# A change to a kernel

A Trainium2 kernel in raw Bass. Each change is traced through the code before it is run; then its result is given, and at the end why.

## The inputs

From the reference program:

~~~python
D_MODEL = 2048
BATCH = 1
SEQ = 256
DEPTH = 2
PLE_DIM = 256
POOL_EXPAND = 2
E_POOL = POOL_EXPAND * D_MODEL
POOL_WINDOWS = (2, 4, 8, 16)
N_POOL_GROUPS = len(POOL_WINDOWS)
G_POOL = E_POOL // N_POOL_GROUPS
N_HEADS = D_MODEL // 128
Q_RANK = 512
KV_RANK = 512
NOPE_DIM = 128
ROPE_DIM = 64
V_DIM = 128
QK_DIM = NOPE_DIM + ROPE_DIM
E_MLA = N_HEADS * V_DIM
ROPE_THETA = 10000.0
Q_BLOCK = 128
SM_SCALE = QK_DIM ** -0.5
NEG_INF = -1e30
EPS = 1e-6
N_POOL_LAYERS = (DEPTH + 1) // 2
N_MLA_LAYERS = DEPTH // 2
MLA_IN_DIM = Q_RANK + KV_RANK + ROPE_DIM + E_MLA
DEPTH_2 = 1
MEM_LEN = 256
HEAD_DIM = 64
A_WIDTH = 3 * D_MODEL // 8
A_HEADS = A_WIDTH // HEAD_DIM
A_PATTERNS = ((128, 1), (512, 4), (2048, 16))
B_WIDTH = D_MODEL // 4
B_HEADS = B_WIDTH // HEAD_DIM
BLOCK_Q = 128
C_HEADS = 4
C_VW = 3 * D_MODEL // 8
C_DV = C_VW // C_HEADS
C_DK = C_DV // 2
C_KW = C_HEADS * C_DK
C_GATE_RANK = 16
C_GATE_TAU = 16.0
C_CHUNK = 64
MIX_WIDTH = A_WIDTH + B_WIDTH + C_VW
def setup_inputs(seed=0):
    out = dict(first_inputs(seed))
    for name, value in second_inputs(seed + 1).items():
        if name != "x":
            out[name + "_2"] = value
    return out
def setup_inputs(seed=0):
    import zlib
    import numpy as np
    out = dict(_drawn_inputs(seed))
    spreads = {}
    factors = {'pool_scale': 2.949,
     'mla_q_norm': 4.87,
     'mla_kv_norm': 3.716,
     'ple_norm': 8.0,
     'mem_norm_2': 8.0,
     'f_bias_2': 64.0,
     'c_gate_b_2': 7.554,
     'c_norm_2': 5.779,
     'norm_cross_2': 8.0,
     'conv_b_2': 38.233,
     'norm_ffn_2': 8.0}
    for name, (base, spread) in spreads.items():
        noise = np.random.default_rng([zlib.crc32(name.encode()), seed]).standard_normal(out[name].shape)
        drawn = base * np.exp(spread * noise) if base else spread * noise
        out[name] = __import__('jax').numpy.asarray(drawn.astype(out[name].dtype))
    for name, factor in factors.items():
        out[name] = (out[name] * factor).astype(out[name].dtype)
    return out
~~~

## The kernel

This version passes the check below. Parts that the changes do not touch are left out, as marked.

~~~python
import math
from contextlib import ExitStack, contextmanager
import numpy as np
import concourse.bass as bass
from concourse import mybir
F32, F32R, I32 = mybir.dt.float32, mybir.dt.float32r, mybir.dt.int32
ACT = mybir.ActivationFunctionType
ALU = mybir.AluOpType
AXX = mybir.AxisListType.X
D = 2048
T = 256
KT = D // 128
NCH = D // 512
# ... lines 14 to 20 left out
A_H, B_H, C_H, C_DK, C_DV = 12, 8, 4, 96, 192
# ... lines 22 to 33 left out
MASKED = -1e30
RAW, RING, LEAD = 8, 4, 3
LINEARS = [("pool", 160, 24), ("pool_out", 64, 4), ("proj0", 4, 4), ("gate0", 32, 4), ("mla_in", 49, 7), ("uq", 12, 6),
# ... lines 37 to 39 left out
CHUNKS_END = {n: sum(c for _, _, c in LINEARS[:k + 1]) for k, (n, _, _) in enumerate(LINEARS)}
TOTAL_UNITS = UNITS_END["down"]
GAIN_TILES = [
    [("pre0", 16), ("pre1", 16), ("ple0", 16), ("ple1", 16), ("pool_scale", 32), ("q_norm", 4), ("kv_norm", 4), ("mix", 16)],
    [("cross", 16), ("ffn", 16), ("mem", 16), ("conv_b", 43)],
    [("conv_w0", 43), ("conv_w1", 43)],
    [("conv_w2", 43)],
]
GAIN = {name: 128 * t + sum(n for _, n in tile[:k]) for t, tile in enumerate(GAIN_TILES) for k, (name, _) in enumerate(tile)}
def shape_constants():
    s, t = np.arange(128)[:, None], np.arange(256)[None, :]
    ident = np.eye(128, dtype=np.float32)
# ... lines 52 to 59 left out
    causal = np.where(s + 128 - t >= 0, 0.0, MASKED).astype(np.float32)
# ... lines 61 to 90 left out
    def at(self, name, k=0):
        v = self.n.get(name, 0) + k
        return self.reg * self.per[name] + v if self.reg is not None and self.per.get(name) else v
    def add(self, name, k=1):
        self.n[name] = self.n.get(name, 0) + k
    @contextmanager
    def loop(self, reg, turns, **per):
        begin = dict(self.n)
        self.reg, self.per = reg, per
        yield
        got = {k: v - begin.get(k, 0) for k, v in self.n.items() if v != begin.get(k, 0)}
        assert got == {k: v for k, v in per.items() if v}, f"loop counts {got}, said {per}"
        for k, v in got.items():
            self.n[k] = begin.get(k, 0) + turns * v
        self.reg, self.per = None, {}
def units_of(nkt, width=512):
# ... lines 107 to 110 left out
def build(nc, a, out):
# ... lines 112 to 114 left out
    def S(name):
        if name not in sems:
            sems[name] = ctx.enter_context(nc.semaphore(name))
        return sems[name]
    base = (nc.sbuf_base + 63) // 64 * 64
    limit = nc.sbuf_usable_end
    def at(name, off, shape, dt=F32):
        size = int(np.prod(shape[1:])) * 4
        assert base + off + size <= limit, (name, base + off + size - limit)
        return nc.alloc_sbuf_tensor_at(name, shape, dt, offset=base + off)[:]
# ... lines 125 to 133 left out
    ident = fixed("identity", [128, 128])
    gain = fixed("gain_columns", [128, 512])
    causal = fixed("causal_mask", [128, 256])
    junk = fixed("junk", [128, 512])
    sums = fixed("square_sums", [128, 16, 2, 4])
    ms = fixed("mean_square", [128, 16, 2])
    rt = fixed("root", [128, 16, 2])
    rstd = fixed("rstd", [128, 16, 2])
# ... lines 142 to 144 left out
    def arena(name, off, shape, dt=F32):
        return at(name, A0 + off, shape, dt)
    xh = arena("x_hi", 0, [128, KT, T], F32R)
    xl = arena("x_lo", 16384, [128, KT, T], F32R)
    rows = arena("gain_rows", 32768, [128, 4, 128])
# ... lines 150 to 158 left out
    outt = arena("mixer_out", 65536, [128, 2, D])
# ... lines 160 to 168 stand in the diff
    gm = arena("mla_gate", 42496, [128, 2, D])
# ... lines 170 to 179 left out
    posi = arena("positions", 112640, [128, 2], I32)
    posf = arena("positions_f", 112672, [128, 2])
    freqs = arena("rope_freq", 112704, [128, 32])
# ... lines 183 to 190 left out
    LG_ = [arena(f"logits{j}", 7680 * j + 5632, [128, 512]) for j in range(4)]
# ... lines 192 to 195 left out
    KVM = 115456 - 512
    memt = arena("mem_tokens", 32768, [128, 2, D])
    kvm = arena("mem_kv", KVM, [128, 2, 1024])
    z = arena("z", 32768, [128, 2, Z_W])
    relb = arena("rel_bias", 82112, [128, A_H, T])
    mix = arena("mixed", 94400, [128, 2, D])
# ... lines 202 to 228 left out
    osq = arena("gla_squares", 32768 + 4 * Z_W, [128, 2, C_H, C_DV])
# ... lines 230 to 238 stand in the diff
    fout = arena("final_out", 8192, [128, 2, D])
    ps = ctx.enter_context(nc.psum_tensor("ps", [128, 8, 512], F32))[:]
    def MM(s, tt):
        return ps[:, 2 * s + tt, :]
    def TB(b):
        return ps[:, 4 + b, :]
# ... lines 245 to 257 left out
    def tokens(ap):
        return ap.rearrange("(t p) n -> p t n", p=128)
    UNITS_POOL = 4 * 8 + 2 * 4
    WB = len(WINDOWS)
    def products(eng, linear, more=0):
        eng.wait_ge(S("w_used"), UNITS_END[linear] + RING + more)
    def evacuated(eng, linear):
# ... lines 265 to 270 stand in the diff
    def gated(eng, n, chunks=4):
        eng.wait_ge(S("gated"), 2 + 4 * n + chunks)
# ... lines 273 to 278 stand in the diff
        t = Tally()
        def unit(src, kts, width):
            slot = t.n.get("unit", 0) % RAW
            sp.wait_ge(S("w_lo"), t.at("unit", 1))
            if t.reg is not None:
                sp.sem_inc(S("units_begun"), 1)
            n = len(kts) * width
            dst = raw[:, slot, 0:n].rearrange("p (k n) -> p k n", n=width)
            sp.dma_start(dst, src).then_inc(S(f"raw_full{slot}"), 16)
            t.add("unit")
        def chunk(w, nkt, col, width=512):
            for kts in units_of(nkt, width):
# ... lines 291 to 313 stand in the diff
                    chunk(w_pool, KT, g * 1024 + (half * E_POOL + c * 512))
# ... lines 315 to 318 left out
        with sp.Fori(0, 2) as g, t.loop(g, 2, unit=32):
            for c in range(2):
                chunk(w_pout, 32, g * 1024 + c * 512)
        def columns(w, col=0):
            with sp.Fori(0, 2) as g, t.loop(g, 2, unit=16):
                for c in range(2):
                    chunk(w, KT, g * 1024 + (c * 512 + col))
        def layer_end(n):
            for c in range(NCH):
                chunk(w_proj[n], 2, c * 512)
            columns(w_gate[n])
# ... lines 330 to 336 left out
        with sp.Fori(0, 2) as g, t.loop(g, 2, unit=8):
# ... lines 338 to 343 left out
        with sp.Fori(0, 6) as g, t.loop(g, 6, unit=16):
# ... lines 345 to 351 left out
        with sp.Fori(0, 10) as g, t.loop(g, 10, unit=16):
# ... lines 353 to 364 left out
    def _(pe):
        t = Tally()
        pe.sem_inc(S("w_used"), RING)
# ... lines 368 to 373 left out
        def to_bank(src, f0, tiles=2):
            b = take_bank()
            for k in range(tiles):
                for tt in range(2):
                    f = f0 + k * 128
                    last = pe.transpose(TB(b)[:, k * 256 + tt * 128:k * 256 + tt * 128 + 128], src[:, tt, f:f + 128], ident)
            last.then_inc(S("t_full"), 1)
        def xpose(src, nkt, ready=None):
            for g in range(nkt // 2):
                if ready:
                    ready(g)
                to_bank(src, g * 256)
        def last_banks(n):
            total = t.n["bank"]
            def ready(k):
                if k % 2 == 0:
                    g = total - n + k // 2
                    pe.wait_ge(S(f"t_free{g % 4}"), g // 4 + 2)
            return ready
        def chunk(xhi, xlo, nkt, width=512, ready=None):
# ... lines 394 to 396 left out
            for kts in units:
# ... lines 398 to 410 left out
                last.then_inc(S("w_used"), 1)
                t.add("unit")
# ... lines 413 to 424 stand in the diff
            last = pe.transpose(TB(b)[:, n * 128:n * 128 + r], rows[0:r, n, :], ident[0:r, 0:r])
        last.then_inc(S("t_full"), 1)
        pe.wait_ge(S("h_in"), 32)
        xpose(h, KT)
        pe.wait_ge(S("band_in"), 16)
        ready = last_banks(8)
        with pe.Fori(0, WB) as g, t.loop(g, WB, unit=UNITS_POOL, chunk=6, set0=3, set1=3, bank=8, bank0=2, bank1=2,
                                         bank2=2, bank3=2):
# ... lines 433 to 448 left out
            for b in range(4):
                pe.wait_ge(S(f"t_free{b}"), t.at(f"bank{b}", 1))
            before = []
# ... lines 452 to 454 left out
            for c in range(2):
# ... lines 456 to 476 stand in the diff
        for tt in range(2):
            last = pe.transpose(TB(b)[0:64, tt * 128:tt * 128 + 128], kpe[:, tt, :], ident)
        last.then_inc(S("t_full"), 1)
# ... lines 480 to 485 left out
        with pe.Fori(0, 2) as g, t.loop(g, 2, unit=8, chunk=4, set0=2, set1=2):
            for c in range(4):
                chunk(klh, kll, 4, ready=ready_kv if c == 0 else None)
        def attention(name, heads, d, dv, v_src, keys0=128, pe_part=False, forget=False):
# ... lines 490 to 531 left out
                t.add("at", 4)
# ... lines 533 to 549 stand in the diff
        b = take_bank()
        pe.matmul(TB(b)[0:A_H, 0:384], reltab, relone, start=True, stop=True).then_inc(S("t_full"), 1)
        b = take_bank()
        for tt in range(2):
            last = pe.transpose(TB(b)[0:16, tt * 128:tt * 128 + 128], z[:, tt, Z_GL:Z_GL + 16], ident)
        last.then_inc(S("t_full"), 1)
        banks_read(pe, t)
        for tt in range(2):
# ... lines 558 to 589 left out
        for tt in range(2):
# ... lines 591 to 608 left out
        for hd in range(C_H):
            v0, v1 = (z[:, tt, Z_VC + hd * C_DV:Z_VC + (hd + 1) * C_DV] for tt in range(2))
            pe.matmul(ps[:, hd, 0:C_DV], gat[:, 0, hd, :], v0, start=True, stop=True)
            pe.matmul(ps[:, hd, C_DV:2 * C_DV], gat[:, 2, hd, :], v0, start=True, stop=False)
# ... lines 613 to 644 stand in the diff
    @block.scalar
    def _(act):
        t = Tally()
        def hi(k):
            for _ in range(k):
                u = t.n.get("unit", 0)
                if t.reg is not None or u < TOTAL_UNITS:
                    slot = u % RAW
                    full = 16 * (u // RAW + 1)
                    act.wait_ge(S(f"raw_full{slot}"), t.reg * (t.per["unit"] * 16 // RAW) + full if t.reg is not None else full)
                    act.wait_ge(S("w_used"), t.at("unit", 1))
                    act.activation(w_hi[:, u % RING, :], raw[:, slot, :], ACT.Copy).then_inc(S("w_hi"), 1)
                t.add("unit")
        def chunk(units):
            hi(units)
            s = t.n.get("chunk", 0) % 2
            t.add("chunk")
            act.wait_ge(S("w_used"), t.at("unit", RING - LEAD))
            return s
        def skip(units):
            hi(units)
            t.add("chunk")
        def xpose_hi(dst, nkt, g0=None):
            for g in range(nkt // 2):
                act.wait_ge(S("t_full"), t.at("bank", 1))
                bank = TB(t.n["bank"] % 4)
                if g0 is None:
                    last = act.activation(dst[:, 2 * g:2 * g + 2, :].rearrange("p k n -> p (k n)"), bank, ACT.Copy)
                else:
                    for k in range(2):
                        last = act.activation(dst[:, 2 * g + k, :], bank[:, k * 256:k * 256 + 256], ACT.Copy,
                                              scale=gain[:, g0 + 2 * g + k:g0 + 2 * g + k + 1])
                last.then_inc(S("x_hi"), 1)
                t.add("bank")
        def square(src, dst, scale=1.0):
            if t.n.get("junk"):
                act.wait_ge(S("junk_written"), t.at("junk"))
            act.activation(junk, src, ACT.Square, scale=scale, accum_out=dst).then_inc(S("junk_written"), 1)
            t.add("junk")
        def squares(src, slot):
            for tt in range(2):
                for c in range(NCH):
# ... lines 687 to 692 stand in the diff
        def read_out(s, dst, func=ACT.Copy, scale=None, width=512):
# ... lines 694 to 700 stand in the diff
            last = act.activation(gain[:, n * 128:n * 128 + r], TB(0)[:, n * 128:n * 128 + r], ACT.Copy)
        last.then_inc(S("t_free0"), 1)
# ... lines 703 to 710 stand in the diff
        act.wait_ge(S("rstd0"), 1)
        with act.Fori(0, WB) as g, t.loop(g, WB, unit=UNITS_POOL, chunk=6, bank=8):
# ... lines 713 to 720 left out
            for c in range(2):
                for k2 in range(2):
                    b = t.n["bank"] % 4
                    act.wait_ge(S("t_full"), t.at("bank", 1))
                    for k in range(2):
                        f = c * 4 + 2 * k2 + k
                        last = act.activation(y32[:, bass.ds(g * 8 + f, 1), :].rearrange("p o n -> p (o n)"),
                                              TB(b)[:, k * 256:k * 256 + 256], ACT.Copy,
                                              scale=gain[:, bass.ds(g * 8 + (GAIN["pool_scale"] + f), 1)])
                    last.then_inc(S(f"t_free{b}"), 1)
                    t.add("bank")
        banks_read(act, t)
# ... lines 733 to 768 stand in the diff
        read_out(chunk(1), lambda tt: kpe[:, tt, :], scale=3, width=64)
        with act.Fori(0, 2) as g, t.loop(g, 2, unit=16, chunk=2):
# ... lines 771 to 784 left out
        with act.Fori(0, 2) as g, t.loop(g, 2, unit=8, chunk=4):
            for c in range(4):
                read_out(chunk(2), lambda tt: kv[:, tt, bass.ds(g * 2048 + c * 512, 512)], scale=5)
        def attention(heads, d, keys0=128, pe_part=False):
            nk = keys0 + 256
            with act.Fori(0, heads // 4) as i, t.loop(i, heads // 4, at=4):
# ... lines 791 to 801 left out
                for j in range(4):
                    act.wait_ge(S("at_PT"), t.at("at", 1 + j))
                    act.activation(PTS[j].rearrange("p k n -> p (k n)")[:, 0:nk], TB(j)[:, 0:nk], ACT.Copy).then_inc(S("at_PTE"), 1)
# ... lines 805 to 826 stand in the diff
        act.activation(relrow, TB(b)[0:A_H, 0:384], ACT.Copy).then_inc(S(f"t_free{b}"), 1)
        t.add("bank")
        act.wait_ge(S("ones_set"), 2)
        act.wait_ge(S("t_full"), t.at("bank", 1))
        b = t.n["bank"] % 4
        act.activation(glt[0:16, :], TB(b)[0:16, 0:256], ACT.Copy).then_inc(S(f"t_free{b}"), 1)
# ... lines 833 to 841 left out
        act.activation(la, la, ACT.Exp, scale=-1.0).then_inc(S("gate_exp"), 1)
# ... lines 843 to 876 left out
        for tt in range(2):
# ... lines 878 to 880 left out
# ... lines 881 to 919 stand in the diff
            skip(len(units_of(FKT)))
# ... lines 921 to 924 left out
    def _(dve):
# ... lines 926 to 929 left out
        dve.sem_inc(S("gated"), 2)
        dve.sem_inc(S("at_done"), 4)
        dve.sem_inc(S("at_PTE"), 4)
        def link(ins):
            ins.then_inc(S("dve_chain"), 1)
            t.add("chain")
            dve.wait_ge(S("dve_chain"), t.at("chain"))
        def lo(k):
            for _ in range(k):
                u = t.n.get("unit", 0)
                if t.reg is not None or u < TOTAL_UNITS:
                    dve.wait_ge(S("w_hi"), t.at("unit", 1))
                    dve.tensor_tensor(w_lo[:, u % RING, :], raw[:, u % RAW, :], w_hi[:, u % RING, :].bitcast(F32), ALU.subtract)\
                       .then_inc(S("w_lo"), 1)
                t.add("unit")
        def chunk(units):
            lo(units)
            s = t.n.get("chunk", 0) % 2
            t.add("chunk")
            dve.wait_ge(S("w_used"), t.at("unit", RING - LEAD))
            return s
        def skip(units):
            lo(units)
            t.add("chunk")
        def xpose_lo(dst, hi_part, nkt, g0=None):
            for g in range(nkt // 2):
# ... lines 956 to 961 left out
                else:
                    for k in range(2):
                        c = g0 + 2 * g + k
                        last = dve.scalar_tensor_tensor(dst[:, 2 * g + k, :], TB(b)[:, k * 256:k * 256 + 256], gain[:, c:c + 1],
                                                        hi_part[:, 2 * g + k, :].bitcast(F32), ALU.mult, ALU.subtract)
# ... lines 967 to 972 stand in the diff
        def inverse(slot):
            dve.wait_ge(S(f"root{slot}"), 1)
            dve.reciprocal(rstd[:, slot, :], rt[:, slot, :]).then_inc(S(f"rstd{slot}"), 1)
            dve.wait_ge(S(f"rstd{slot}"), 1)
        def norm(slot, width=D):
# ... lines 978 to 983 stand in the diff
            last = dve.tensor_scalar(ang[:, tt, :], freqs, posf[:, tt:tt + 1], None, ALU.mult)
# ... lines 985 to 992 left out
        link(dve.tensor_scalar(red, red, -2 * math.pi, math.pi / 2, ALU.mult, ALU.add))
# ... lines 994 to 1004 stand in the diff
            xpose_lo(pll, plh, 8)
# ... lines 1006 to 1019 left out
        def columns(turns=2, units=8):
            with dve.Fori(0, turns) as g, t.loop(g, turns, unit=2 * units, chunk=2):
                for c in range(2):
                    skip(units)
        def layer_end(n, slot, mixer):
            evacuated(dve, mixer)
# ... lines 1026 to 1032 stand in the diff
                                                    ALU.mult, ALU.mult)
                link(last)
# ... lines 1035 to 1063 stand in the diff
        evacuated(dve, "mla_in")
# ... lines 1065 to 1076 left out
        last = rope(kpe[:, :, 0:32], kpe[:, :, 32:64], rc_cos, rc_sin, [x[:, :, 0, :] for x in (ra, rb, rc_, rd)])
# ... lines 1078 to 1083 left out
        with dve.Fori(0, 2) as g, t.loop(g, 2, unit=8, chunk=4):
# ... lines 1085 to 1088 left out
        for tt in range(2):
# ... lines 1090 to 1095 left out
        def attention(heads, dv, scale, mask, put, keys0=128):
# ... lines 1097 to 1118 left out
        def gated_into(q, hd, src, r):
            g = gm[:, q, bass.ds(hd * VD, VD)]
# ... lines 1121 to 1138 stand in the diff
        dve.wait_ge(S("hyb_in"), 16 * 7)
        t.add("bank", 2)
        for tt in range(2):
            dve.tensor_tensor(lx[:, tt, C_KW:C_KW + B_H], z[:, tt, Z_FL:Z_FL + B_H], fbias, ALU.add)
        for tt in range(2):
            dve.wait_ge(S("t_full"), t.at("bank", 1))
# ... lines 1145 to 1162 left out
        def attn_part(tt, lv, first=False):
# ... lines 1164 to 1174 left out
        for tt in range(2):
# ... lines 1176 to 1185 left out
        for tt in range(2):
# ... lines 1187 to 1195 left out
        link(dve.tensor_tensor(oc8, oc8, cnb.unsqueeze(1).broadcast_to([128, 8, C_DV]), ALU.mult))
# ... lines 1197 to 1227 stand in the diff
            dve.wait_ge(S("t_full"), t.at("bank", 2))
# ... lines 1229 to 1267 stand in the diff
        dve.wait_ge(S("final_gain_in"), 16)
        for tt in range(2):
# ... lines 1270 to 1272 left out
    def _(pool):
# ... lines 1274 to 1283 left out
                t.add("at", 4)
# ... lines 1285 to 1295 stand in the diff
        products(pool, "z")
# ... lines 1297 to 1343 left out
~~~

## The check

Each version is built for the chip and then run in the instruction-level simulator with its race detector on. The run must end, and the outputs must be finite and agree with the reference within bounds. A version can fail by a data race, a semaphore race, a deadlock, NaN or inf, wrong values, a read of memory that it has not written, or a refusal by the build. The simulator fills memory that was never written with NaN and refuses most reads of bytes that still belong to an earlier tile. The race detector takes semaphore waits and drains, with what follows from them, as order. Queue order serves between TensorE's matmuls and transposes, except in the row-tile case below; on another engine it does not order a compute instruction's write after an earlier compute instruction's read, whatever the distance. It also counts as data races, when nothing orders them, two engines on one PSUM bank and 32-partition quadrant, reads included; two matmuls from different row tiles of one tiling mode into one bank and quadrant; and two Pool instructions in which different Q7 cores both read or both write the same 16 partitions, the cores being counted from each operand's start partition. A wait on an engine's compute instruction covers its earlier compute instructions. Most reads of SBUF or PSUM bytes last written under another tensor's name are refused, padding included.

## Change 1, to the kernel above

~~~diff
--- before.py
+++ after.py
@@ -160,9 +160,9 @@
     proj = arena("ple_proj", 81920, [128, 2, D])
     pgain = arena("post_gain", 98304, [128, D])
     sig = arena("ple_gate", 106496, [128, 2, 2, 512])
-    ptok = arena("ple_tokens", 114688, [128, 2, 256])
-    ph = arena("ple_hi", 116736, [128, 2, T], F32R)
-    pl = arena("ple_lo", 118784, [128, 2, T], F32R)
+    ptok = arena("ple_tokens", 116736, [128, 2, 256])
+    ph = arena("ple_hi", 118784, [128, 2, T], F32R)
+    pl = arena("ple_lo", 120832, [128, 2, T], F32R)
     lat = arena("latents", 32768, [128, 2, 1024])
     kpe = arena("k_pe", 40960, [128, 2, 64])
     kpt = arena("k_pe_T", 41472, [64, T])
@@ -230,9 +230,9 @@
     cqt = arena("cross_q", 32768, [128, 2, 512])
     cot = arena("cross_out", 36864, [128, 2, 512])
     fy = arena("ffn_y", 32768, [128, FKT, T])
-    fgs = arena("ffn_gate", 76800, [128, 2, 512])
-    fvs = arena("ffn_val", 80896, [128, 2, 512])
-    fcv = arena("ffn_conv", 84992, [128, 4, T])
+    fgs = arena("ffn_gate", 108544, [128, 2, 512])
+    fvs = arena("ffn_val", 112640, [128, 2, 512])
+    fcv = arena("ffn_conv", 116736, [128, 4, T])
     fyl = arena("ffn_y_lo", 32768, [128, FKT, T], F32R)
     fyh = arena("ffn_y_hi", 76800, [128, FKT, T], F32R)
     fgain = arena("final_gain", 0, [128, D])
@@ -265,6 +265,9 @@
         for back in (2, 1):
             c = CHUNKS_END[linear] - back
             eng.wait_ge(S(f"mm_free{c % 2}"), c // 2 + 2)
+    def chunk_out(eng, linear, c):
+        n = CHUNKS_END[linear] - 4 + c
+        eng.wait_ge(S(f"mm_free{n % 2}"), n // 2 + 2)
     def banks_read(eng, t):
         for b in range(4):
             eng.wait_ge(S(f"t_free{b}"), (t.n["bank"] - b + 3) // 4 + 1)
@@ -273,6 +276,17 @@
     AT = {"mla": 0, "a": 16, "b": 28, "cross": 36, "end": 40}
     def heads_done(eng, before):
         eng.wait_ge(S("at_done"), AT[before] + 4)
+    vectors = {"pre0": a["pre_norm"][0], "pre1": a["pre_norm"][1], "ple0": a["ple_norm"][0], "ple1": a["ple_norm"][1],
+               "pool_scale": a["pool_scale"][0], "q_norm": a["mla_q_norm"][0], "kv_norm": a["mla_kv_norm"][0],
+               "mix": a["norm_mix_2"][0], "cross": a["norm_cross_2"][0], "ffn": a["norm_ffn_2"][0],
+               "mem": a["mem_norm_2"], "conv_b": a["conv_b_2"][0], "conv_w0": a["conv_w_2"][0, 0],
+               "conv_w1": a["conv_w_2"][0, 1], "conv_w2": a["conv_w_2"][0, 2]}
+    def load_gains(eng, tiles, sem):
+        for n in tiles:
+            at_row = 0
+            for name, r in GAIN_TILES[n]:
+                eng.dma_start(rows[at_row:at_row + r, n, :], vectors[name].rearrange("(r c) -> r c", c=128)).then_inc(S(sem), 16)
+                at_row += r
     block = ctx.enter_context(nc.Block())
     @block.sync
     def _(sp):
@@ -291,23 +305,9 @@
                 unit(w[:, kts[0]:kts[-1] + 1, bass.ds(col, width)], kts, width)
         def load(dst, src, sem):
             sp.dma_start(dst, src).then_inc(S(sem), 16)
-        load(ident, a["c_ident"], "ident_in")
         for tt in range(2):
             load(h[:, tt, :], a["x"][0, tt * 128:(tt + 1) * 128, :], "h_in")
-        vectors = {"pre0": a["pre_norm"][0], "pre1": a["pre_norm"][1], "ple0": a["ple_norm"][0], "ple1": a["ple_norm"][1],
-                   "pool_scale": a["pool_scale"][0], "q_norm": a["mla_q_norm"][0], "kv_norm": a["mla_kv_norm"][0],
-                   "mix": a["norm_mix_2"][0], "cross": a["norm_cross_2"][0], "ffn": a["norm_ffn_2"][0],
-                   "mem": a["mem_norm_2"], "conv_b": a["conv_b_2"][0], "conv_w0": a["conv_w_2"][0, 0],
-                   "conv_w1": a["conv_w_2"][0, 1], "conv_w2": a["conv_w_2"][0, 2]}
-        for n, tile in enumerate(GAIN_TILES):
-            at_row = 0
-            for name, r in tile:
-                load(rows[at_row:at_row + r, n, :], vectors[name].rearrange("(r c) -> r c", c=128), "rows_in")
-                at_row += r
-        load(posi, a["positions"].rearrange("o (t p) -> p (o t)", p=128), "pos_in")
-        load(freqs, a["c_freq"].broadcast_to([128, 32]), "pos_in")
         load(band.rearrange("p w n -> p (w n)"), a["c_band"], "band_in")
-        load(causal, a["c_causal"], "causal_in")
         with sp.Fori(0, WB) as g, t.loop(g, WB, unit=UNITS_POOL):
             for half in range(2):
                 for c in range(2):
@@ -413,12 +413,32 @@
             t.add("chunk")
             t.add(f"set{s}")
             return s
+        def first_chunk(src, source_ready=None):
+            first = t.n["bank"]
+            def turn(g):
+                if source_ready:
+                    source_ready(g)
+                to_bank(src, g * 256)
+            def ready(k):
+                if k % 2 == 0:
+                    if k // 2 + 3 < KT // 2:
+                        turn(k // 2 + 3)
+                    n = first + k // 2
+                    pe.wait_ge(S(f"t_free{n % 4}"), n // 4 + 2)
+            for g in range(3):
+                turn(g)
+            chunk(xh, xl, KT, ready=ready)
+        def linear(src, source_ready=None):
+            first_chunk(src, source_ready)
+            for _ in range(3):
+                chunk(xh, xl, KT)
         def columns(xhi=xh, xlo=xl, nkt=KT, turns=2, ready=None):
             with pe.Fori(0, turns) as g, t.loop(g, turns, unit=2 * len(units_of(nkt)), chunk=2, set0=1, set1=1):
                 for c in range(2):
                     chunk(xhi, xlo, nkt, ready=ready if c == 0 else None)
         pe.wait_ge(S("ident_in"), 16)
-        pe.wait_ge(S("rows_in"), 16 * sum(len(x) for x in GAIN_TILES))
+        pe.wait_ge(S("rows_in0"), 16 * len(GAIN_TILES[0]))
+        pe.wait_ge(S("rows_in1"), 16 * sum(len(x) for x in GAIN_TILES[1:]))
         b = take_bank()
         for n, tile in enumerate(GAIN_TILES):
             r = sum(x for _, x in tile)
@@ -456,21 +476,18 @@
                 pe.wait_ge(S(before[c][0]), before[c][1])
                 for k2 in range(2):
                     to_bank(mxs[:, c, :, :], k2 * 256)
+        pe.wait_ge(S("ple_in0"), 16)
+        xpose(ptok, 2)
+        ready_ple = last_banks(1)
         columns(yh, yl, 32, ready=lambda k: pe.wait_ge(S("y_lo"), k // 8 + 1) if k % 8 == 0 else None)
-        def layer_end(n):
-            pe.wait_ge(S(f"ple_in{n}"), 16)
-            xpose(ptok, 2)
-            ready = last_banks(1)
+        def layer_end(n, ready_ple):
             for c in range(NCH):
-                chunk(ph, pl, 2, ready=ready if c == 0 else None)
-            xpose(h, KT, lambda g: pe.wait_ge(S(f"h_post{n}"), g // 2 + 1))
-            columns(ready=last_banks(8))
-        layer_end(0)
-        gated(pe, 0)
-        xpose(h, KT)
-        ready = last_banks(8)
-        for n, width in enumerate((512, 512, 64)):
-            chunk(xh, xl, KT, width, ready if n == 0 else None)
+                chunk(ph, pl, 2, ready=ready_ple if c == 0 else None)
+            linear(h, lambda g: pe.wait_ge(S(f"h_post{n}"), g // 2 + 1))
+        layer_end(0, ready_ple)
+        first_chunk(h, lambda g: gated(pe, 0, g // 2 + 1))
+        chunk(xh, xl, KT)
+        chunk(xh, xl, KT, 64)
         columns()
         pe.wait_ge(S("k_roped"), 1)
         b = take_bank()
@@ -533,17 +550,17 @@
             pe.wait_ge(S("at_done"), t.at("at", 4))
         pe.wait_ge(S("mla_ready"), 1)
         attention("mla", HEADS, 128, VD, lambda kb, hd: kv[:, kb, bass.ds(hd * 256 + 128, 128)], pe_part=True)
-        xpose(gm, KT)
-        columns(ready=last_banks(8))
-        layer_end(1)
+        pe.wait_ge(S("ple_in1"), 16)
+        xpose(ptok, 2)
+        ready_ple = last_banks(1)
+        linear(gm)
+        layer_end(1, ready_ple)
         pe.wait_ge(S("mem_in"), 16)
-        xpose(memt, KT)
-        ready = last_banks(8)
-        for c in range(2):
-            chunk(xh, xl, KT, ready=ready if c == 0 else None)
-        gated(pe, 1)
-        xpose(h, KT)
-        columns(turns=6, ready=last_banks(8))
+        first_chunk(memt)
+        chunk(xh, xl, KT)
+        first_chunk(h, lambda g: gated(pe, 1, g // 2 + 1))
+        chunk(xh, xl, KT)
+        columns(turns=5)
         chunk(xh, xl, KT, 24)
         evacuated(pe, "z")
         pe.wait_ge(S("hyb_in"), 16 * 7)
@@ -613,32 +630,35 @@
             last = pe.matmul(ps[:, hd, C_DV:2 * C_DV], gat[:, 1, hd, :], v1, start=False, stop=True)
         last.then_inc(S("gla_o"), 1)
         pe.wait_ge(S("mix_ready"), 1)
-        xpose(mix, KT)
-        columns(ready=last_banks(8))
-        evacuated(pe, "out2")
-        xpose(h, KT)
-        chunk(xh, xl, KT, ready=last_banks(8))
+        linear(mix)
+        first_chunk(h, lambda g: chunk_out(pe, "out2", g // 2))
         evacuated(pe, "cq")
         attention("cross", 4, 128, 128, lambda kb, hd: kvm[:, kb, bass.ds(hd * 128 + 512, 128)], keys0=256)
         xpose(cot, 4)
         ready = last_banks(2)
         for c in range(NCH):
             chunk(xh, xl, 4, ready=ready if c == 0 else None)
-        evacuated(pe, "co")
-        xpose(h, KT)
-        def up_pair(width, ready=None):
-            before = []
-            for r in (ready, None):
-                s = chunk(xh, xl, KT, width, r)
-                before.append((f"mm_free{s}", t.at(f"set{s}", 1)))
-            for n, src in enumerate((fgs, fvs)):
-                pe.wait_ge(S(before[n][0]), before[n][1])
-                for k2 in range(2):
-                    to_bank(src, k2 * 256, min(2, width // 128 - 2 * k2))
-        ready = last_banks(8)
-        with pe.Fori(0, 10) as g, t.loop(g, 10, unit=16, chunk=2, set0=1, set1=1, bank=4, bank0=1, bank1=1, bank2=1, bank3=1):
-            up_pair(512, ready)
-        up_pair(384)
+        first_chunk(h, lambda g: chunk_out(pe, "co", g // 2))
+        def to_features(src, width, s, v):
+            pe.wait_ge(S(f"mm_free{s}"), v)
+            for k2 in range(2):
+                to_bank(src, k2 * 256, min(2, width // 128 - 2 * k2))
+        def gate_out(width):
+            s = t.n["chunk"] % 2
+            to_features(fgs, width, s, t.at(f"set{s}", 1))
+        def up_turn(width, next_width):
+            chunk(xh, xl, KT, width)
+            gate_out(width)
+            chunk(xh, xl, KT, next_width)
+            s = t.n["chunk"] % 2
+            to_features(fvs, width, s, t.at(f"set{s}", 1))
+        with pe.Fori(0, 9) as g, t.loop(g, 9, unit=16, chunk=2, set0=1, set1=1, bank=4, bank0=1, bank1=1, bank2=1, bank3=1):
+            up_turn(512, 512)
+        up_turn(512, 384)
+        chunk(xh, xl, KT, 384)
+        gate_out(384)
+        s = (t.n["chunk"] - 1) % 2
+        to_features(fvs, 384, s, t.at(f"set{s}", 1))
         for c in range(NCH):
             chunk(fyh, fyl, FKT, ready=lambda k: pe.wait_ge(S("fy_lo"), k // 8 + 1) if k % 8 == 0 and c == 0 else None)
         assert t.n["unit"] == TOTAL_UNITS and t.n["chunk"] == CHUNKS_END["down"], t.n
@@ -687,6 +707,23 @@
                     square(src[:, tt, c * 512:(c + 1) * 512], sums[:, slot, tt, c:c + 1])
             act.wait_ge(S("junk_written"), t.at("junk"))
             act.sem_inc(S(f"sums{slot}"), 1)
+        def first_chunk(g0=None, src=None, slot=None):
+            for g in range(KT // 2):
+                xpose_hi(xh[:, 2 * g:2 * g + 2, :], 2, None if g0 is None else g0 + 2 * g)
+                hi(1)
+                if src is not None:
+                    c, tt = g // 2, g % 2
+                    square(src[:, tt, c * 512:(c + 1) * 512], sums[:, slot, tt, c:c + 1])
+            if src is not None:
+                act.wait_ge(S("junk_written"), t.at("junk"))
+                act.sem_inc(S(f"sums{slot}"), 1)
+                root(slot)
+            s = t.n["chunk"] % 2
+            t.add("chunk")
+            act.wait_ge(S("w_used"), t.at("unit", RING - LEAD))
+            if src is not None:
+                act.wait_ge(S(f"rstd{slot}"), 1)
+            return s
         def root(slot):
             act.wait_ge(S(f"mean_square{slot}"), 1)
             act.activation(rt[:, slot, :], ms[:, slot, :], ACT.Sqrt).then_inc(S(f"root{slot}"), 1)
@@ -694,7 +731,12 @@
             for tt in range(2):
                 last = act.activation(dst(tt), MM(s, tt)[:, 0:width], func, scale=1.0 if scale is None else rstd[:, scale, tt:tt + 1])
             last.then_inc(S(f"mm_free{s}"), 1)
+        act.dma_start(ident, a["c_ident"]).then_inc(S("ident_in"), 16)
+        load_gains(act, (0,), "rows_in0")
         hi(LEAD)
+        act.wait_ge(S("h_in"), 32)
+        squares(h, 0)
+        root(0)
         act.wait_ge(S("t_full"), 1)
         for n, tile in enumerate(GAIN_TILES):
             r = sum(x for _, x in tile)
@@ -703,8 +745,6 @@
         t.add("bank")
         act.wait_ge(S("t_free0"), 2)
         xpose_hi(xh, KT, GAIN["pre0"])
-        squares(h, 0)
-        root(0)
         act.wait_ge(S("rope_reduced"), 2)
         act.activation(rc_sin, ang, ACT.Sin)
         act.activation(rc_cos, red, ACT.Sin).then_inc(S("rope_tables"), 1)
@@ -733,36 +773,24 @@
         products(act, "pool")
         for n in range(4):
             act.activation(yh[:, 8 * n:8 * n + 8, :], y32[:, 8 * n:8 * n + 8, :], ACT.Copy).then_inc(S("y_hi"), 1)
-        def mixer_out(units, slot):
-            with act.Fori(0, 2) as g, t.loop(g, 2, unit=2 * units, chunk=2, junk=4):
-                for c in range(2):
-                    s = chunk(units)
-                    for tt in range(2):
-                        square(MM(s, tt), sums[:, slot, tt, bass.ds(g * 2 + c, 1)])
-                    read_out(s, lambda tt: outt[:, tt, bass.ds(g * 1024 + c * 512, 512)])
+        def mixer_chunk(s, slot, c):
+            for tt in range(2):
+                square(MM(s, tt), sums[:, slot, tt, c:c + 1])
+            read_out(s, lambda tt: outt[:, tt, c * 512:(c + 1) * 512])
         def layer_end(n, slot):
             root(slot)
-            xpose_hi(ph, 2)
             for c in range(NCH):
                 read_out(chunk(1), lambda tt: proj[:, tt, c * 512:(c + 1) * 512])
-            xpose_hi(xh, KT, GAIN[f"ple{n}"])
-            squares(h, slot + 1)
-            root(slot + 1)
-            act.wait_ge(S(f"rstd{slot + 1}"), 1)
-            with act.Fori(0, 2) as g, t.loop(g, 2, unit=16, chunk=2, gated=2):
-                for c in range(2):
-                    s = chunk(8)
-                    act.wait_ge(S("gated"), t.at("gated", 1))
-                    t.add("gated")
-                    read_out(s, lambda tt: sig[:, c, tt, :], ACT.Sigmoid, scale=slot + 1)
-        mixer_out(16, 1)
+            for c in range(NCH):
+                s = first_chunk(GAIN[f"ple{n}"], h, slot + 1) if c == 0 else chunk(8)
+                act.wait_ge(S("gated"), 4 * n + c + 1)
+                read_out(s, lambda tt: sig[:, c % 2, tt, :], ACT.Sigmoid, scale=slot + 1)
+        xpose_hi(ph, 2)
+        for c in range(NCH):
+            mixer_chunk(chunk(16), 1, c)
         layer_end(0, 1)
-        xpose_hi(xh, KT, GAIN["pre1"])
-        squares(h, 3)
-        root(3)
-        act.wait_ge(S("rstd3"), 1)
         for c in range(2):
-            s = chunk(8)
+            s = first_chunk(GAIN["pre1"], h, 3) if c == 0 else chunk(8)
             for tt in range(2):
                 square(MM(s, tt), sums[:, 4 + c, tt, 0:1], rstd[:, 3, tt:tt + 1])
             read_out(s, lambda tt: lat[:, tt, c * 512:(c + 1) * 512], scale=3)
@@ -805,22 +833,17 @@
                 t.add("at", 4)
         attention(HEADS, 128, pe_part=True)
         heads_done(act, "a")
-        xpose_hi(xh, KT)
-        mixer_out(8, 6)
+        xpose_hi(ph, 2)
+        for c in range(NCH):
+            mixer_chunk(chunk(8) if c else first_chunk(), 6, c)
         layer_end(1, 6)
-        xpose_hi(xh, KT, GAIN["mem"])
-        squares(memt, 8)
-        root(8)
-        act.wait_ge(S("rstd8"), 1)
         for c in range(2):
-            read_out(chunk(8), lambda tt: kvm[:, tt, c * 512:(c + 1) * 512], scale=8)
-        xpose_hi(xh, KT, GAIN["mix"])
-        squares(h, 9)
-        root(9)
-        act.wait_ge(S("rstd9"), 1)
-        with act.Fori(0, 6) as g, t.loop(g, 6, unit=16, chunk=2):
+            read_out(chunk(8) if c else first_chunk(GAIN["mem"], memt, 8), lambda tt: kvm[:, tt, c * 512:(c + 1) * 512], scale=8)
+        for c in range(2):
+            read_out(chunk(8) if c else first_chunk(GAIN["mix"], h, 9), lambda tt: z[:, tt, c * 512:(c + 1) * 512], scale=9)
+        with act.Fori(0, 5) as g, t.loop(g, 5, unit=16, chunk=2):
             for c in range(2):
-                read_out(chunk(8), lambda tt: z[:, tt, bass.ds(g * 1024 + c * 512, 512)], scale=9)
+                read_out(chunk(8), lambda tt: z[:, tt, bass.ds(g * 1024 + (c * 512 + 1024), 512)], scale=9)
         read_out(chunk(1), lambda tt: z[:, tt, 6144:Z_W], scale=9, width=24)
         act.wait_ge(S("t_full"), t.at("bank", 1))
         b = t.n["bank"] % 4
@@ -881,39 +904,39 @@
         act.activation(cst[:, 1, :], cst[:, 0, :], ACT.Sqrt).then_inc(S("gla_root"), 1)
         t.add("bank", 2 + 1 + 2 * 7)
         act.wait_ge(S("gla_o"), 1)
-        xpose_hi(xh, KT)
-        for c in range(NCH):
+        first_chunk()
+        for c in range(1, NCH):
             skip(8)
         products(act, "out2")
-        xpose_hi(xh, KT, GAIN["cross"])
-        evacuated(act, "out2")
-        squares(h, 10)
-        root(10)
-        act.wait_ge(S("rstd10"), 1)
-        read_out(chunk(8), lambda tt: cqt[:, tt, :], scale=10)
+        read_out(first_chunk(GAIN["cross"], h, 10), lambda tt: cqt[:, tt, :], scale=10)
         attention(4, 128, keys0=256)
         heads_done(act, "end")
         xpose_hi(xh, 4)
         for c in range(NCH):
             skip(2)
         products(act, "co")
-        xpose_hi(xh, KT, GAIN["ffn"])
-        evacuated(act, "co")
-        squares(h, 11)
-        root(11)
-        act.wait_ge(S("rstd11"), 1)
-        def up_pair(width):
-            read_out(chunk(8), lambda tt: fgs[:, tt, 0:width], scale=11, width=width)
-            skip(8)
+        read_out(first_chunk(GAIN["ffn"], h, 11), lambda tt: fgs[:, tt, :], scale=11)
+        def silu_conv(width):
             act.wait_ge(S("conv_done"), t.at("conv", 1))
             act.activation(fcv[:, 0:width // 128, :], fcv[:, 0:width // 128, :], ACT.Silu).then_inc(S("conv_silu"), 1)
             t.add("conv")
             t.add("bank", 4)
-        with act.Fori(0, 10) as g, t.loop(g, 10, unit=16, chunk=2, conv=1, bank=4):
-            up_pair(512)
-        up_pair(384)
-        banks_read(act, t)
-        for n in range(6):
+        def up_turn(width, next_width):
+            skip(8)
+            hi(4)
+            silu_conv(width)
+            read_out(chunk(4), lambda tt: fgs[:, tt, 0:next_width], scale=11, width=next_width)
+        with act.Fori(0, 9) as g, t.loop(g, 9, unit=16, chunk=2, conv=1, bank=4):
+            up_turn(512, 512)
+        up_turn(512, 384)
+        for n in range(4):
+            act.wait_ge(S("y_pairs"), 2 * n + 2)
+            act.activation(fyh[:, 8 * n:8 * n + 8, :], fy[:, 8 * n:8 * n + 8, :], ACT.Copy).then_inc(S("fy_hi"), 1)
+            hi(2)
+        t.add("chunk")
+        silu_conv(384)
+        act.wait_ge(S("y_pairs"), 11)
+        for n in range(4, 6):
             k = slice(8 * n, min(8 * n + 8, FKT))
             act.activation(fyh[:, k, :], fy[:, k, :], ACT.Copy).then_inc(S("fy_hi"), 1)
         for c in range(NCH):
@@ -967,6 +990,18 @@
                 last.then_inc(S(f"t_free{b}"), 1)
                 t.add("bank")
                 t.add("xh")
+        def first_chunk(g0=None, slot=None, between=None):
+            for g in range(KT // 2):
+                k = slice(2 * g, 2 * g + 2)
+                xpose_lo(xl[:, k, :], xh[:, k, :], 2, None if g0 is None else g0 + 2 * g)
+                lo(1)
+                if between:
+                    between(g)
+            if slot is not None:
+                norm(slot)
+            s = t.n["chunk"] % 2
+            t.add("chunk")
+            return s
         def mean(slot, width, cols=NCH):
             link(dve.reduce_sum(ms[:, slot, :], sums[:, slot, :, 0:cols], AXX))
             dve.tensor_scalar(ms[:, slot, :], ms[:, slot, :], 1.0 / width, EPS, ALU.mult, ALU.add).then_inc(S(f"mean_square{slot}"), 1)
@@ -978,6 +1013,8 @@
             dve.wait_ge(S(f"sums{slot}"), 1)
             mean(slot, width)
             inverse(slot)
+        lo(LEAD)
+        norm(0)
         dve.wait_ge(S("pos_in"), 32)
         link(dve.tensor_copy(posf, posi))
         for tt in range(2):
@@ -994,11 +1031,9 @@
         link(dve.tensor_tensor(red, red, ang, ALU.add))
         dve.tensor_scalar(red, red, PI, -PI, ALU.min, ALU.max).then_inc(S("rope_reduced"), 1)
         dve.tensor_scalar(ang, ang, PI, -PI, ALU.min, ALU.max).then_inc(S("rope_reduced"), 1)
-        lo(LEAD)
         t.add("bank")
         dve.wait_ge(S("t_free0"), 2)
         xpose_lo(xl, xh, KT, GAIN["pre0"])
-        norm(0)
         with dve.Fori(0, WB) as g, t.loop(g, WB, unit=UNITS_POOL, chunk=6, bank=8, xh=4):
             for c in range(3):
                 skip(8)
@@ -1026,7 +1061,7 @@
             mean(slot, D)
             inverse(slot)
             dve.wait_ge(S(f"post_gain_in{n}"), 16)
-            for c in range(NCH):
+            def update(c):
                 cols = slice(c * 512, c * 512 + 512)
                 for tt in range(2):
                     last = dve.scalar_tensor_tensor(outt[:, tt, cols], outt[:, tt, cols], rstd[:, slot, tt:tt + 1], pgain[:, cols],
@@ -1035,29 +1070,31 @@
                 for tt in range(2):
                     last = dve.tensor_tensor(h[:, tt, cols], h[:, tt, cols], outt[:, tt, cols], ALU.add)
                 last.then_inc(S(f"h_post{n}"), 1)
-            xpose_lo(pl, ph, 2)
+            update(0)
+            skip(1)
+            update(1)
+            for c in range(3):
+                skip(1)
+            first_chunk(GAIN[f"ple{n}"], slot + 1, lambda g: update(g + 2) if g < 2 else None)
+            evacuated(dve, f"proj{n}")
             for c in range(NCH):
-                skip(1)
-            xpose_lo(xl, xh, KT, GAIN[f"ple{n}"])
-            norm(slot + 1)
-            evacuated(dve, f"proj{n}")
-            with dve.Fori(0, 2) as g, t.loop(g, 2, unit=16, chunk=2, chain=2):
-                for c in range(2):
-                    s = chunk(8)
-                    k = t.n["chunk"] - 1
-                    dve.wait_ge(S(f"mm_free{s}"), g * 1 + (k // 2 + 2))
-                    for tt in range(2):
-                        last = dve.tensor_tensor(sig[:, c, tt, :], sig[:, c, tt, :], proj[:, tt, bass.ds(g * 1024 + c * 512, 512)], ALU.mult)
-                    link(last)
-                    for tt in range(2):
-                        hc = h[:, tt, bass.ds(g * 1024 + c * 512, 512)]
-                        last = dve.tensor_tensor(hc, hc, sig[:, c, tt, :], ALU.add)
-                    last.then_inc(S("gated"), 1)
+                if c:
+                    lo(8)
+                    t.add("chunk")
+                dve.wait_ge(S("w_used"), t.at("unit", RING - LEAD))
+                k = t.n["chunk"] - 1
+                dve.wait_ge(S(f"mm_free{k % 2}"), k // 2 + 2)
+                cols = slice(c * 512, c * 512 + 512)
+                for tt in range(2):
+                    last = dve.tensor_tensor(sig[:, c % 2, tt, :], sig[:, c % 2, tt, :], proj[:, tt, cols], ALU.mult)
+                link(last)
+                for tt in range(2):
+                    last = dve.tensor_tensor(h[:, tt, cols], h[:, tt, cols], sig[:, c % 2, tt, :], ALU.add)
+                last.then_inc(S("gated"), 1)
+        xpose_lo(pl, ph, 2)
         columns(units=16)
         layer_end(0, 1, "pool_out")
-        xpose_lo(xl, xh, KT, GAIN["pre1"])
-        norm(3)
-        skip(8)
+        first_chunk(GAIN["pre1"], 3)
         skip(8)
         skip(1)
         columns()
@@ -1121,18 +1158,16 @@
             return dve.scalar_tensor_tensor(g, src, r, g, ALU.mult, ALU.mult)
         dve.wait_ge(S("causal_in"), 16)
         attention(HEADS, VD, (NOPE + ROPE) ** -0.5, lambda hd: causal, gated_into)
-        t.add("bank", 8)
-        t.n["bank"] -= 8
-        xpose_lo(xl, xh, KT)
-        columns()
+        xpose_lo(pl, ph, 2)
+        first_chunk()
+        for c in range(1, NCH):
+            skip(8)
         layer_end(1, 6, "mla_out")
-        xpose_lo(xl, xh, KT, GAIN["mem"])
-        norm(8)
+        first_chunk(GAIN["mem"], 8)
         skip(8)
+        first_chunk(GAIN["mix"], 9)
         skip(8)
-        xpose_lo(xl, xh, KT, GAIN["mix"])
-        norm(9)
-        columns(6)
+        columns(5)
         skip(1)
         evacuated(dve, "z")
         products(dve, "z")
@@ -1197,31 +1232,29 @@
         dve.wait_ge(S("rc_silu"), 1)
         mc = mix[:, :, A_W + B_W:D]
         dve.tensor_tensor(mc, mc, oc.rearrange("p t h n -> p t (h n)"), ALU.mult).then_inc(S("mix_ready"), 1)
-        xpose_lo(xl, xh, KT)
         def add_chunk(s, col):
             for tt in range(2):
                 hc = h[:, tt, bass.ds(col, 512)]
                 last = dve.tensor_tensor(hc, hc, MM(s, tt), ALU.add)
             last.then_inc(S(f"mm_free{s}"), 1)
-        with dve.Fori(0, 2) as g, t.loop(g, 2, unit=16, chunk=2):
-            for c in range(2):
-                add_chunk(chunk(8), g * 1024 + c * 512)
-        xpose_lo(xl, xh, KT, GAIN["cross"])
-        norm(10)
-        skip(8)
+        s = first_chunk()
+        dve.wait_ge(S("w_used"), t.at("unit", RING - LEAD))
+        add_chunk(s, 0)
+        for c in range(1, NCH):
+            add_chunk(chunk(8), c * 512)
+        first_chunk(GAIN["cross"], 10)
         attention(4, 128, 128 ** -0.5, None, into(cot, 128, 0), keys0=256)
         xpose_lo(xl, xh, 4)
         for c in range(NCH):
             add_chunk(chunk(2), c * 512)
-        xpose_lo(xl, xh, KT, GAIN["ffn"])
-        norm(11)
-        def up_pair(width, tile):
+        first_chunk(GAIN["ffn"], 11)
+        def up_turn(width, tile, then, units=8):
             nt = width // 128
-            skip(8)
-            s = chunk(8)
+            s = chunk(units)
             for tt in range(2):
                 last = dve.tensor_scalar(fvs[:, tt, 0:width], MM(s, tt)[:, 0:width], rstd[:, 11, tt:tt + 1], None, ALU.mult)
             last.then_inc(S(f"mm_free{s}"), 1)
+            lo(min(then, 1))
             b0 = t.n["bank"] % 4
             bank = lambda k: TB((b0 + k // 2) % 4)[:, (k % 2) * 256:(k % 2) * 256 + 256]
             col = lambda name, k: gain[:, bass.ds(tile + (GAIN[name] + k), 1)]
@@ -1229,39 +1262,47 @@
             for k in range(nt):
                 last = dve.tensor_scalar(fcv[:, k, :], bank(k), col("conv_w2", k), col("conv_b", k), ALU.mult, ALU.add)
             link(last)
+            lo(min(then, 1))
             for k in range(nt):
                 last = dve.scalar_tensor_tensor(fcv[:, k, 1:T], bank(k)[:, 0:T - 1], col("conv_w1", k), fcv[:, k, 1:T], ALU.mult, ALU.add)
             link(last)
+            lo(min(then, 1))
             for k in range(nt):
                 last = dve.scalar_tensor_tensor(fcv[:, k, 2:T], bank(k)[:, 0:T - 2], col("conv_w0", k), fcv[:, k, 2:T], ALU.mult, ALU.add)
                 if k == 1:
                     last.then_inc(S(f"t_free{b0}"), 1)
-                elif k == nt - 1:
-                    last.then_inc(S(f"t_free{(b0 + 1) % 4}"), 1)
+            link(last)
+            dve.sem_inc(S(f"t_free{(b0 + 1) % 4}"), 1)
+            dve.sem_inc(S("conv_done"), 1)
             t.add("bank", 2)
-            dve.wait_ge(S(f"t_free{(b0 + 1) % 4}"), t.at("conv") + (b0_count(b0 + 1)))
-            dve.nop().then_inc(S("conv_done"), 1)
             t.add("conv")
+            if then:
+                skip(then - 3)
+            dve.wait_ge(S("t_full"), t.at("bank", 2))
             dve.wait_ge(S("conv_silu"), t.at("conv"))
-            dve.wait_ge(S("t_full"), t.at("bank", 2))
             for k2 in range(2):
                 n = min(2, nt - 2 * k2)
                 b = t.n["bank"] % 4
-                dve.tensor_tensor(fy[:, bass.ds(tile + 2 * k2, n), :], fcv[:, 2 * k2:2 * k2 + n, :],
-                                  TB(b)[:, 0:n * 256].rearrange("p (k n) -> p k n", n=256), ALU.mult).then_inc(S(f"t_free{b}"), 1)
+                ins = dve.tensor_tensor(fy[:, bass.ds(tile + 2 * k2, n), :], fcv[:, 2 * k2:2 * k2 + n, :],
+                                        TB(b)[:, 0:n * 256].rearrange("p (k n) -> p k n", n=256), ALU.mult)
+                ins.then_inc(S("y_pairs") if k2 else S(f"t_free{b}"), 1)
                 t.add("bank")
-        b_start = t.n["bank"]
-        def b0_count(b):
-            b %= 4
-            n = (b_start - b + 3) // 4
-            return n + 2
-        with dve.Fori(0, 10) as g, t.loop(g, 10, unit=16, chunk=2, chain=2, bank=4, conv=1):
-            up_pair(512, g * 4)
-        up_pair(384, 40)
-        for n in range(6):
+            dve.wait_ge(S("y_pairs"), t.at("pair", 1))
+            dve.sem_inc(S(f"t_free{b}"), 1)
+            t.add("pair")
+        with dve.Fori(0, 9) as g, t.loop(g, 9, unit=16, chunk=2, chain=3, bank=4, conv=1, pair=1):
+            up_turn(512, g * 4, 8)
+        up_turn(512, 36, 8)
+        def y_lo(n):
             k = slice(8 * n, min(8 * n + 8, FKT))
             dve.wait_ge(S("fy_hi"), n + 1)
             dve.tensor_tensor(fyl[:, k, :], fy[:, k, :], fyh[:, k, :].bitcast(F32), ALU.subtract).then_inc(S("fy_lo"), 1)
+        for n in range(4):
+            y_lo(n)
+            lo(2)
+        up_turn(384, 40, 0, units=0)
+        for n in range(4, 6):
+            y_lo(n)
         for c in range(NCH):
             add_chunk(chunk(len(units_of(FKT))), c * 512)
         norm(12)
@@ -1285,11 +1326,16 @@
         def load(dst, src, sem):
             pool.dma_start(dst, src).then_inc(S(sem), 16)
         def layer_end(n):
-            products(pool, "pool" if n == 0 else "ukv", 1)
+            products(pool, "pool" if n == 0 else "ukv", 8)
             load(pgain, a["post_norm"][n:n + 1, :].broadcast_to([128, D]), f"post_gain_in{n}")
-            load(ptok, tokens(a["p"][n, 0]), f"ple_in{n}")
+        load(posi, a["positions"].rearrange("o (t p) -> p (o t)", p=128), "pos_in")
+        load(freqs, a["c_freq"].broadcast_to([128, 32]), "pos_in")
+        load_gains(pool, (1, 2, 3), "rows_in1")
+        load(causal, a["c_causal"], "causal_in")
+        load(ptok, tokens(a["p"][0, 0]), "ple_in0")
         layer_end(0)
         pool.wait_ge(S("mla_ready"), 2)
+        load(ptok, tokens(a["p"][1, 0]), "ple_in1")
         stage(HEADS, 128, lambda hd: qt[:, :, bass.ds(hd * 192, 192)], lambda hd: kv[:, :, bass.ds(hd * 256, 128)], q_cols=192)
         layer_end(1)
         load(memt, tokens(a["mem_2"][0]), "mem_in")
~~~

### Trace

1. Hunks in order.
- Arena: `ptok`, `ph`, `pl` move to 116736, 118784, 120832; `fgs`, `fvs`, `fcv` move to 108544, 112640, 116736.
- Helpers: `chunk_out` (waits on mm_free); `vectors` and `load_gains` leave the SP block. SP keeps the h and band loads; identity and gain loads move to the ACT and Pool queues (rows_in0, rows_in1).
- PE: `first_chunk`/`linear` interleave transposes (PSUM banks 4 to 7) with the first chunk; the ptok transpose is earlier; the FFN loop is rotated (`up_turn`, 9 turns plus a tail).
- ACT: `first_chunk`, early `squares(h, 0)`, unrolled mixer and gate chunks, FFN tail copying `fyh` before the last silu.
- DVE: the same shape, `y_pairs` added, `update(c)` split, `y_lo` interleaved with `lo(2)`.
- Pool: `products(..., 8)`, ptok loads moved.

2. Start-up. Do the gain waits match their increments? Tile 0 has 8 names, so rows_in0 reaches 128; tiles 1 to 3 have 4+2+1 = 7, so rows_in1 reaches 112. PE waits for exactly these. ACT runs `hi(LEAD)`, squares, then `root(0)` waiting on mean_square0; DVE runs `lo(LEAD)`, then `norm(0)`, which supplies it after sums0. Neither waits for the other's later work, so there is no cycle.

3. `first_chunk`. Let F be the first bank number. PE issues turns 0, 1, 2; at k=0 it issues turn 3, whose bank is a fresh one of the four, then waits t_free for bank number F+0 at `n // 4 + 2`, which DVE increments after the lo part, itself after x_hi. At k=2, turn 4 reuses the bank just waited for. At k=8, turn 7 is issued; k=10 to 14 only wait.
ACT at group g runs `hi(1)` on unit U0+3+g, which needs unit U0+g-1 used, so PE must have passed group g-1, whose lo part precedes this. The last trip g=7 needs unit U0+6. The chain always moves forward.
Overwriting `xh` is safe: a turn's t_full follows the older matmuls in TensorE order, and the check accepts that order.

4. Layer end. PE waits `h_post{n}` at g//2+1. DVE runs update(0) and update(1) before `first_chunk`, and update(2), update(3) after groups 0 and 1; turn 4 needs update(2), which is issued after group 0. ACT's `square` on column block g//2 follows t_full of bank g, hence the update. `gated` starts at 2; ACT's `4 * n + c + 1` at c=2, n=0 asks for 3, which means chunk 0's use of sig slot 0 is over. Balanced.

5. Mixer, mem and out2. `products(pool, "ukv", 8)` waits until eight mla_out units are used; the last gm transpose is issued at k=8, before unit 8 ends, so `memt` over gm is ordered. `z` over `memt` follows the junk_written wait. `chunk_out` for out2 at c uses n//2+2, the value after that chunk's evacuation; ACT's squares inherit it through t_full. The layouts of kv, qt, y32 and the rope temporaries are left out, so ptok's early loads against them cannot be judged here.

6. FFN loop, parities. Gate chunk i, val chunk i+1: after val, `t.n["chunk"]` is i+2, so `gate_out` names set i%2, right; after the next gate it is i+3, so `fvs` names set (i+1)%2, right. ACT converts 8+4+4 = 16 units a turn; DVE 8+1+1+1+5 = 16. Three `link` calls match chain=3. ACT's four early units need only units up to gate1[2] used, and PE reaches those after `gate_out`, which needs only fgs and a free bank. No deadlock over turns 0, 4 or 8.

7. Does the next turn write `fcv` while the multiply still reads it? `dve.wait_ge(S("y_pairs"), t.at("pair", 1))` follows the multiply, so that is ordered. The t_free increment for b0+1 comes after `link(last)`, so its reads are complete.

8. Moved FFN buffers against `fyh`. `fyh` starts at 76800, with 43 tiles of 256*4 = 1024 bytes, ending at 120832. `fgs` is 108544 to 112640, `fvs` to 116736, `fcv` to 120832. They occupy `fyh` tiles 31 to 42. Formerly all `fyh` copies came after `up_pair(384)` and `banks_read`; both now stand later or are gone. Which copies come early?
`for n in range(4)` writes `fyh[:, 8 * n:8 * n + 8, :]`, so tiles 0 to 31. Trip n=0 covers 76800 to 84992; n=2 ends at 101376; n=3 covers 101376 to 109568. The last trip takes in 108544 to 109568, which is tile 31 and exactly `fgs[:, 0, 0:256]`.

9. Is `fgs` still live then? `up_turn(512, 384)` on ACT has just written gate 10 into `fgs[:, tt, 0:384]`. PE reads it in `gate_out(384)`, placed after `chunk(xh, xl, KT, 384)`; its k2=0 `to_bank` transposes `fgs` tt=0, columns 0 to 255. So the bytes are needed.
What orders the n=3 copy after that transpose? Its explicit wait is `y_pairs` >= 8, met in turn 7 of ten. Before it, ACT's three `hi(2)` reach converted unit index 8 counted from val chunk 10's start, which requires only that chunk's unit 4 used. Transposes come after unit 7. No wait reaches the transpose.

10. In the other direction, does PE wait for the copy before reading? Unit 7's lo part comes in DVE's third `lo(2)`, after `y_lo(2)`, which waits fy_hi >= 3, that is copies 0 to 2. Copy 3 is not included. `gate_out` waits mm_free of gate chunk 20, incremented by ACT before any of these copies. So neither access is ordered with the other: ACT's write of `fyh` tile 31 and PE's read of `fgs` are a race.

11. Remaining tail. `silu_conv(384)` and `y_pairs` >= 11 precede copies 4 and 5, which cover the rest of fgs, fvs and fcv; by then those are read. Only tile 31 is exposed. Should the copy land first, PE would also read bytes written under another name and gate values would be wrong, but the missing order holds on every schedule.

12. Forecast: the ring, bank and semaphore counts hold; the early `fyh` copy overlaps live `fgs` by 1024 bytes a partition with no ordering wait. A data race in SBUF is the likeliest first report, with a refused stale read as the alternative.

Verdict before the run: it fails with a data race (chance of passing: 5 in 100).

### Result

The version failed with a data race.

~~~text
RaceCondition: Single-core race (core 0)
READ(ffn_gate_164) without proper synchronization with prior op WRITE(ffn_y_hi_168) which is Activation instruction #1475, but this READ is only synchronized with Activation instructions through #1473.
Prior Instruction I-13261 : ACT Activation wait:S[y_pairs]>=8 out=[dt.float32r@ffn_y_hi_168_set+6144:[[11008, 128], [1, 2048]]] in=[dt.float32@ffn_y_163_set+6144:[[11008, 128], [1, 2048]], 0, 1, 0] func=ActivationFunctionType.Copy  update:S[fy_hi]++1
Current Instruction I-9408 :  PE Matmult wait:S[t_free2]>=49 out=[dt.float32@ps_set+3072:[[4096, 128], [1, 128]]] in=[dt.float32@identity_53_set:[[128, 128], [1, 128]], dt.float32@ffn_gate_164_set:[[1024, 128], [1, 128]]] start_tensor_calc=True stop_tensor_calc=True is_transpose=True tile_size=(128, 128) tile_position=(0, 0) 
~~~

## Trying a fix

Steps 8 to 10 found this fault: Activation #1475, waiting `y_pairs` >= 8, is copy n=3 into `ffn_y_hi`, and the PE transpose reads `ffn_gate`. Starting `fgs` at 109568, where tile 31 ends, removes the shared bytes without delaying the copy.

~~~diff
--- before.py
+++ after.py
@@ -231,7 +231,7 @@
     cot = arena("cross_out", 36864, [128, 2, 512])
     fy = arena("ffn_y", 32768, [128, FKT, T])
-    fgs = arena("ffn_gate", 108544, [128, 2, 512])
-    fvs = arena("ffn_val", 112640, [128, 2, 512])
-    fcv = arena("ffn_conv", 116736, [128, 4, T])
+    fgs = arena("ffn_gate", 109568, [128, 2, 512])
+    fvs = arena("ffn_val", 113664, [128, 2, 512])
+    fcv = arena("ffn_conv", 117760, [128, 4, T])
     fyl = arena("ffn_y_lo", 32768, [128, FKT, T], F32R)
     fyh = arena("ffn_y_hi", 76800, [128, FKT, T], F32R)
~~~

Early copies end at 109568, so they miss all three buffers; copies 4 and 5 still wait for `y_pairs` >= 11. `fcv` now ends at 121856, below the ends of `pl` (122880) and `kvm` (123136), so space suffices. The shifted buffers meet `kvm` bytes whose readers finish before the FFN. The remaining risk is a left-out tensor, or a later fault in the tail that this race hid. Chance of passing: 88 in 100.

The patched version passed the check.

The pass confirms that the overlap was the fault and bears out the space claim for this check; the patched version was not run on a chip. It cures the fault by separating the bytes, adds no order and keeps all four early copies. It gives up only 1024 more bytes a partition past the end of `fyh`. Copy n=3 could instead follow `silu_conv(384)`, at the cost of one early copy, but then DVE's `y_lo(3)` must also move behind `up_turn(384, 40, 0, units=0)`: left where it is, it waits for `fy_hi` >= 4 while ACT waits for `conv_done`, a deadlock. That form was not run.

## Why change 1 failed

Two tensors may share bytes only if waits, or another order that the engines keep, put each use of the shared bytes under one name before the next write of them under the other. Before the change `fgs`, `fvs` and `fcv` also lay over `fyh`, but every copy followed `up_pair(384)` and `banks_read(act, t)`.

A chip would be exposed too: the Trainium skill's architecture page has the engines run in parallel, ordered only by semaphores, so PE could transpose `fyh` data as gate values (not run).

The trace in hindsight. Steps 8 to 10 decided it, and a recount confirms them: 76800 + 31 × 1024 = 108544; three `hi(2)` end at unit 8, which needs unit 4 used; unit 7's lo part follows `y_lo(2)`, hence only copies 0 to 2. Step 5 left the early `ptok` loads open on left-out lines; the patched version keeps those loads and passed, which closes that doubt for the check only. The stale read offered as alternative in step 12 was not what was reported.

To carry over. When a copy loop is moved ahead of the last use of scratch buffers that share its output's bytes, compute each early trip's byte range and compare it with every scratch tile still to be read. One tile of overlap needs a wait or an explicit drain that puts that read before the copy, or a layout without it.
